# A change to a kernel

A Trainium2 kernel in Tile. Each change is traced through the code before it is run; then its result is given, and at the end why.

## The inputs

From the reference program:

~~~python
D_MODEL = 1024
BATCH = 1
SEQ = 1024
DEPTH = 2
GRID_W = 64
N_HEADS = 16
N_KV_HEADS = 4
HEAD_DIM = D_MODEL // N_HEADS
GROUP = N_HEADS // N_KV_HEADS
Q_BLOCK = 128
ROPE_THETA = 10000.0
ATTN_QKV = N_HEADS * HEAD_DIM + 2 * N_KV_HEADS * HEAD_DIM
GLA_HEADS = 4
GLA_DK = D_MODEL // 2 // GLA_HEADS
GLA_DV = D_MODEL // GLA_HEADS
GLA_QK = GLA_HEADS * GLA_DK
GLA_V = GLA_HEADS * GLA_DV
GATE_RANK = 16
GATE_TAU = 16.0
GLA_CHUNK = 64
GLA_IN = 2 * GLA_QK + 2 * GLA_V + 2 * GATE_RANK
D_FF = 4 * D_MODEL
N_MIXERS = 2
N_ATTN = (DEPTH + 1) // 2
N_GLA = DEPTH // 2
EPS = 1e-6
kernel_name = 'hybrid_gqa_axialrope_bigla_sqrelu'
_drawn_inputs = setup_inputs
def setup_inputs(seed: int = 0) -> dict:
    key = jax.random.key(seed)
    ks = jax.random.split(key, 16)
    nrm = lambda k, shape, fan_in: jax.random.normal(k, shape, jnp.float32) * (fan_in ** -0.5)
    gain = lambda k, shape: 1.0 + 0.05 * jax.random.normal(k, shape, jnp.float32)
    return {
        'x': jax.random.normal(ks[0], (BATCH, SEQ, D_MODEL), jnp.float32),
        'norm_mix': gain(ks[1], (DEPTH, D_MODEL)),
        'norm_mlp': gain(ks[2], (DEPTH, D_MODEL)),
        'attn_w_qkv': nrm(ks[3], (N_ATTN, D_MODEL, ATTN_QKV), D_MODEL),
        'attn_q_norm': gain(ks[4], (N_ATTN, HEAD_DIM)),
        'attn_k_norm': gain(ks[5], (N_ATTN, HEAD_DIM)),
        'attn_w_o': nrm(ks[6], (N_ATTN, N_HEADS * HEAD_DIM, D_MODEL), N_HEADS * HEAD_DIM),
        'gla_w_in': nrm(ks[7], (N_GLA, D_MODEL, GLA_IN), D_MODEL),
        'gla_w_gate_up': nrm(ks[8], (N_GLA, 2, GATE_RANK, GLA_QK), GATE_RANK),
        'gla_b_gate': 0.1 * jax.random.normal(ks[9], (N_GLA, 2, GLA_QK), jnp.float32),
        'gla_out_norm': gain(ks[10], (N_GLA, GLA_DV)),
        'gla_w_o': nrm(ks[11], (N_GLA, GLA_V, D_MODEL), GLA_V),
        'mlp_w_in': nrm(ks[12], (DEPTH, D_MODEL, D_FF), D_MODEL),
        'mlp_w_out': nrm(ks[13], (DEPTH, D_FF, D_MODEL), D_FF),
        'final_norm': gain(ks[14], (D_MODEL,)),
    }
def setup_inputs(seed=0):
    import zlib
    import numpy as np
    out = dict(_drawn_inputs(seed))
    spreads = {}
    factors = {'attn_q_norm': 8.0, 'attn_k_norm': 8.0, 'gla_b_gate': 3.001, 'gla_out_norm': 2.938}
    for name, (base, spread) in spreads.items():
        noise = np.random.default_rng([zlib.crc32(name.encode()), seed]).standard_normal(out[name].shape)
        drawn = base * np.exp(spread * noise) if base else spread * noise
        out[name] = __import__('jax').numpy.asarray(drawn.astype(out[name].dtype))
    for name, factor in factors.items():
        out[name] = (out[name] * factor).astype(out[name].dtype)
    return out
~~~

## The kernel

This version passes the check below.

~~~python
from contextlib import ExitStack
from functools import partial
import concourse.bass as bass
import concourse.tile as tile
from concourse import mybir
from concourse.masks import make_identity
F32 = mybir.dt.float32
F32R = mybir.dt.float32r
AF = mybir.ActivationFunctionType
ALU = mybir.AluOpType
AX = mybir.AxisListType
PSUM = bass.MemoryType.PSUM
DRAM = bass.MemoryType.DRAM
P = 128
D = 1024
S = 1024
KT = D // P
HN = S // 2
HALF = (slice(0, HN), slice(HN, S))
EPS = 1e-6
FF = 4096
NFT = FF // P
FG = 2
NCH = S // P
TW = 132
LEAD = 22
LAG = 3
C_MIX0, C_MLP0, C_MIX1, C_MLP1, C_FIN, C_QA, C_QB, C_KA, C_KB, C_OUT, NCOL = 0, 8, 16, 24, 32, 40, 41, 42, 43, 44, 46
def trunk_kernel(tc, xT, wqk, wv, wo, win0, wout0, gqk, gv, gr, gz, gate, gwo, win1, wout1, cols, rope, cmat, yT):
    nc = tc.nc
    def pool_of(stack, name, bufs=1, side=None):
        return stack.enter_context(tc.tile_pool(name=name, bufs=bufs, side=side, reuse_waits="tile"))
    with ExitStack() as top:
        const = pool_of(top, "const")
        wraw = pool_of(top, "wraw", 2)
        wpool = pool_of(top, "wpool", 3)
        big = pool_of(top, "big", 16)
        tmp = pool_of(top, "tmp")
        psum = top.enter_context(tc.tile_pool(name="psum", bufs=1, space=PSUM))
        dram = top.enter_context(tc.tile_pool(name="dram", bufs=1, space=DRAM))
        nc.scalar.preload_act_table_set("natural_log_exp_and_others")
        colt = const.tile([P, NCOL], F32, name="colt")
        nc.sync.dma_start(out=colt, in_=cols)
        gneg = const.tile([P, NCOL], F32, name="gneg")
        nc.vector.tensor_scalar_mul(gneg, colt, -0.5)
        ident = const.tile([P, P], F32, name="ident")
        make_identity(nc, ident)
        ones_f = const.tile([P, P], F32, name="ones_f")
        nc.vector.memset(ones_f, 1.0)
        ones = const.tile([P, P], F32R, name="ones")
        nc.scalar.copy(out=ones, in_=ones_f)
        epst = const.tile([P, 1], F32, name="epst")
        nc.vector.memset(epst, EPS)
        PS_BUFS = {"a": 4, "b": 2, "c": 2}
        def bank(tag):
            return psum.tile([P, HN], F32, tag=tag, name="ps_" + tag, bufs=PS_BUFS[tag])
        def split(hi, lo, src, leng=None):
            nc.scalar.copy(out=hi, in_=src)
            (leng or nc.vector).tensor_tensor(out=lo, in0=src, in1=hi.bitcast(F32), op=ALU.subtract)
        def load_w(src, pool=None, tag="w"):
            raw = wraw.tile([P, D], F32, tag="raw", name="raw")
            nc.sync.dma_start(out=raw, in_=src)
            pl = pool or wpool
            wh = pl.tile([P, D], F32R, tag=tag + "h", name=tag + "h")
            wl = pl.tile([P, D], F32R, tag=tag + "l", name=tag + "l")
            split(wh, wl, raw)
            return wh, wl
        def mm3(ps, wh, wl, xh, xl, start, stop):
            nc.tensor.matmul(ps, wh, xh, start=start, stop=False)
            nc.tensor.matmul(ps, wh, xl, start=False, stop=False)
            nc.tensor.matmul(ps, wl, xh, start=False, stop=stop)
        def proj(tag, w, x, half):
            ps = bank(tag)
            for k in range(KT):
                ks = slice(k * P, k * P + P)
                mm3(ps, w[0][:, ks], w[1][:, ks], x[0][k][half], x[1][k][half], k == 0, k == KT - 1)
            return ps
        def halves(n):
            return [[None, None] for _ in range(n)]
        def newton(x, eps, out=None):
            r0 = tmp.tile([P, HN], F32, tag="rs_r", name="rs_r")
            nc.scalar.activation(out=r0, in_=x, func=AF.Ln, bias=epst)
            nc.scalar.activation(out=r0, in_=r0, func=AF.Exp, scale=-0.5)
            t = tmp.tile([P, HN], F32, tag="rs_t", name="rs_t")
            nc.vector.tensor_tensor(out=t, in0=r0, in1=r0, op=ALU.mult)
            nc.vector.scalar_tensor_tensor(out=t, in0=x, scalar=eps, in1=t, op0=ALU.add, op1=ALU.mult)
            out = t if out is None else out
            nc.vector.scalar_tensor_tensor(out=out, in0=t, scalar=-3.0, in1=r0, op0=ALU.add, op1=ALU.mult)
            return out
        class SumSquares:
            def __init__(self, eng):
                self.eng, self.acc = eng, None
            def add(self, part):
                sq = tmp.tile([P, HN], F32, tag="sq", name="sq", bufs=2)
                nc.scalar.activation(out=sq, in_=part, func=AF.Square)
                if self.acc is not None:
                    self.eng.tensor_tensor(out=sq, in0=self.acc, in1=sq, op=ALU.add)
                self.acc = sq
            def parts(self):
                ah = tmp.tile([P, HN], F32R, tag="sqh", name="sqh")
                al = tmp.tile([P, HN], F32R, tag="sql", name="sql")
                split(ah, al, self.acc)
                self.acc = ah, al
            def total(self, mat):
                if not isinstance(self.acc, tuple):
                    self.parts()
                ps = bank("c")
                nc.tensor.matmul(ps, mat, self.acc[0], start=True, stop=False)
                nc.tensor.matmul(ps, mat, self.acc[1], start=False, stop=True)
                return ps
            def rms(self, n, out=None):
                x = tmp.tile([P, HN], F32, tag="rs_x", name="rs_x")
                nc.scalar.activation(out=x, in_=self.total(ones), func=AF.Copy, scale=1.0 / n)
                return newton(x, EPS, out)
        def gain_split(h, g, xh, xl, k, half, sums):
            xh[k][half] = big.tile([P, HN], F32R, tag="hi", name="xh")
            xl[k][half] = big.tile([P, HN], F32R, tag="lo", name="xl")
            gk = colt[:, g + k : g + k + 1]
            nc.scalar.activation(out=xh[k][half], in_=h, func=AF.Copy, scale=gk)
            sums.add(h)
            nc.vector.scalar_tensor_tensor(out=xl[k][half], in0=h, scalar=gk, in1=xh[k][half].bitcast(F32), op0=ALU.mult, op1=ALU.subtract)
        def by_token(r, half, rt):
            ps = bank("c")
            for i in range(4):
                nc.tensor.transpose(ps[:, i * P : i * P + P], r[:, i * P : i * P + P], ident)
            nc.scalar.activation(out=rt[:, half * 4 : half * 4 + 4], in_=ps.rearrange("p (a b) -> p a b", b=P)[:, :, 0], func=AF.Copy, scale=-0.5)
        kv_dram = dram.tile([4, P, S], F32, name="kv_dram")
        q_dram = [dram.tile([4, P, S], F32, name=f"q_dram{t}") for t in range(4)]
        with ExitStack() as at:
            right = at.enter_context(ExitStack())
            ph0 = at.enter_context(ExitStack())
            pool = pool_of(ph0, "ph0")
            xh, xl, xr = halves(KT), halves(KT), halves(KT)
            rx = pool.tile([P, 2, HN], F32, name="rx")
            rx2 = pool.tile([P, 2, HN], F32, name="rx2")
            rt = const.tile([P, NCH], F32, name="rt")
            xstack = at.enter_context(ExitStack())
            xpool = pool_of(xstack, "xpool", 16)
            wk = [load_w(wqk[8])]
            for half in range(2):
                for k in range(KT):
                    xr[k][half] = xpool.tile([P, HN], F32, tag="xr", name="xr")
                    nc.sync.dma_start(out=xr[k][half], in_=xT[k][:, HALF[half]])
                if half == 0:
                    wk.append(load_w(wqk[9]))
            for half in range(2):
                sums = SumSquares(nc.vector)
                for k in range(KT):
                    gain_split(xr[k][half], C_MIX0, xh, xl, k, half, sums)
                sums.rms(D, rx[:, half])
                nc.scalar.activation(out=rx2[:, half], in_=rx[:, half], func=AF.Square, scale=0.0625)
                by_token(rx[:, half], half, rt)
            x = (xh, xl)
            xstack.close()
            apool = pool_of(right, "apool", side="right")
            va = apool.tile([P, NCH, 2, 3, 64], F32R, name="va")
            vb = apool.tile([P, NCH, 2, 3, 64], F32R, name="vb")
            kp = pool_of(right, "kp", 2, side="right")
            qps = [pool_of(right, "qp", 1, side="right")]
            sp = pool_of(right, "sp", 2, side="right")
            kst, q1, q2, mx = {}, {}, {}, {}
            def load_k(g):
                a = kp.tile([P, S], F32R, tag="k1", name="k1")
                b = kp.tile([65, S], F32R, tag="k2", name="k2")
                rows = slice(g * 32, g * 32 + 32)
                for i in range(4):
                    nc.sync.dma_start(out=a[i * 32 : i * 32 + 32].bitcast(F32), in_=kv_dram[i, rows])
                for i in range(2):
                    nc.sync.dma_start(out=b[i * 32 : i * 32 + 32].bitcast(F32), in_=kv_dram[i, rows])
                nc.scalar.activation(out=b[64:65], in_=a[64:65].bitcast(F32), func=AF.Copy, scale=0.0, bias=1.0)
                kst[g] = (a, b)
            def load_q(h):
                qp = qps[min(h % 3, 1)]
                a = qp.tile([P, S], F32R, tag="q1", name="q1")
                b = qp.tile([65, S], F32R, tag="q2", name="q2")
                src, rows = q_dram[h // 4], slice((h % 4) * 32, (h % 4) * 32 + 32)
                for i in range(4):
                    nc.sync.dma_start(out=a[i * 32 : i * 32 + 32].bitcast(F32), in_=src[i % 2, rows])
                for i in range(2):
                    nc.sync.dma_start(out=b[i * 32 : i * 32 + 32].bitcast(F32), in_=src[2 + i, rows])
                q1[h], q2[h] = a, b
                mx[h] = sp.tile([P, 16], F32, tag="mx", name="mx")
            def max_step(h, i):
                c, half = i // 2, i % 2
                ps = bank("b")
                nc.tensor.matmul(ps, q1[h][:, c * P : c * P + P], kst[h // 4][0][:, HALF[half]], start=True, stop=True)
                nc.vector.tensor_reduce(out=mx[h][:, half * 8 + c : half * 8 + c + 1], in_=ps, axis=AX.X, op=ALU.max, negate=True)
            def max_end(h):
                m = mx[h]
                nc.vector.tensor_tensor(out=m[:, :8], in0=m[:, :8], in1=m[:, 8:], op=ALU.min)
                pt = bank("b")
                nc.tensor.transpose(pt[:8, :P], m[:, :8], ident)
                row = sp.tile([8, P], F32R, tag="row", name="row")
                nc.scalar.copy(out=row, in_=pt[:8, :P])
                nc.sync.dma_start(out=q2[h][64:65].rearrange("p (a b) -> p a b", a=8).bitcast(F32), in_=row.bitcast(F32))
            tabs = pool.tile([P, 2, S], F32, name="tabs")
            blk = pool.tile([P, P], F32R, name="blk")
            nc.sync.dma_start(out=tabs, in_=rope[:, : 2 * S].rearrange("p (a b) -> p a b", a=2))
            blk_f = pool.tile([P, HN], F32, tag="t2", name="blk_f")[:, :P]
            nc.sync.dma_start(out=blk_f, in_=rope[:, 2 * S :])
            nc.scalar.copy(out=blk, in_=blk_f)
            def qk_tile(t, w=None):
                w = w or [load_w(wqk[2 * t]), load_w(wqk[2 * t + 1])]
                ga, gb = (C_KA, C_KB) if t == 4 else (C_QA, C_QB)
                for half in range(2):
                    pab = [proj("a", w[i], x, half) for i in range(2)]
                    rope_end()
                    sums = SumSquares(nc.vector)
                    for ps in pab:
                        sums.add(ps)
                    ab = []
                    for ps, g, nm in ((pab[0], ga, "qa"), (pab[1], gb, "qb")):
                        u = pool.tile([P, HN], F32, tag=nm, name=nm)
                        nc.scalar.activation(out=u, in_=ps, func=AF.Copy, scale=colt[:, g : g + 1])
                        ab.append(u)
                    sums.parts()
                    rope_late.append(partial(rotate, t, half, sums, *ab))
            rope_late = []
            def rope_end():
                if rope_late:
                    rope_late.pop()()
            def rotate(t, half, sums, a, b):
                sl = HALF[half]
                xq = tmp.tile([P, HN], F32, tag="rs_x", name="rs_x")
                nc.vector.tensor_tensor(out=xq, in0=sums.total(blk), in1=rx2[:, half], op=ALU.mult)
                r = newton(xq, EPS)
                nc.vector.tensor_tensor(out=r, in0=r, in1=rx[:, half], op=ALU.mult)
                cc, ss = tabs[:, 0, sl], tabs[:, 1, sl]
                for i, (u, v, op) in enumerate(((a, b, ALU.subtract), (b, a, ALU.add))):
                    t1 = pool.tile([P, HN], F32, tag="t1", name="t1", bufs=2)
                    t2 = pool.tile([P, HN], F32, tag="t2", name="t2")
                    (nc.gpsimd if i else nc.vector).tensor_tensor(out=t1, in0=u, in1=cc, op=ALU.mult)
                    nc.gpsimd.tensor_tensor(out=t2, in0=v, in1=ss, op=ALU.mult)
                    nc.vector.tensor_tensor(out=t1, in0=t1, in1=t2, op=op)
                    nc.vector.scalar_tensor_tensor(out=t1, in0=t1, scalar=(0.25 if t == 4 else 0.03125), in1=r, op0=ALU.mult, op1=ALU.mult)
                    hi = pool.tile([P, HN], F32R, tag=f"qo{i}", name="qoh")
                    lo = pool.tile([P, HN], F32R, tag=f"qo{2 + i}", name="qol")
                    split(hi, lo, t1)
                    dst = kv_dram if t == 4 else q_dram[t]
                    nc.sync.dma_start(out=dst[i, :, sl], in_=hi.bitcast(F32))
                    nc.sync.dma_start(out=dst[2 + i, :, sl], in_=lo.bitcast(F32))
            def v_tiles():
                wvv = [load_w(wv[i]) for i in range(2)]
                for c in range(NCH):
                    if c == 2:
                        rope_end()
                        ph0.close()
                    ps = bank("a")
                    half, cs = c // 4, slice((c % 4) * P, (c % 4) * P + P)
                    for k in range(KT):
                        ns = slice((k % 4) * 256, (k % 4) * 256 + 256)
                        mm3(ps[:, :256], xh[k][half][:, cs], xl[k][half][:, cs], wvv[k // 4][0][:, ns], wvv[k // 4][1][:, ns], k == 0, k == KT - 1)
                    pv = ps[:, :256].rearrange("p (a b d) -> p a b d", a=2, b=2)
                    for i in range(2):
                        nc.scalar.activation(out=va[:, c, i, ::2], in_=pv[:, i], func=AF.Copy, scale=rt[:, c : c + 1])
                        nc.vector.scalar_tensor_tensor(out=vb[:, c, i, ::2], in0=pv[:, i], scalar=rt[:, c : c + 1], in1=va[:, c, i, ::2].bitcast(F32), op0=ALU.mult, op1=ALU.subtract)
            qk_tile(4, wk)
            qk_tile(0)
            fill = ones_f[:, None, :64].to_broadcast([P, NCH * 2, 64])
            nc.gpsimd.tensor_copy(out=va[:, :, :, 1].rearrange("p c a d -> p (c a) d"), in_=fill)
            nc.gpsimd.tensor_scalar_mul(vb[:, :, :, 1].rearrange("p c a d -> p (c a) d"), fill, 0.0)
            qk_tile(1)
            qk_tile(2)
            qk_tile(3)
            load_k(0)
            load_q(0)
            for i in range(16):
                max_step(0, i)
            max_end(0)
            v_tiles()
            oh, ol = halves(KT), halves(KT)
            pp = pool_of(at, "pp", 4)
            qps.append(pool_of(at, "qp2", 2))
            queue = []
            def scores(h, half, c):
                g, cs, sl = h // 4, slice(c * P, c * P + P), HALF[half]
                ps = bank("a")
                nc.tensor.matmul(ps, kst[g][0][:, cs], q1[h][:, sl], start=True, stop=False)
                nc.tensor.matmul(ps, kst[g][1][:, cs], q2[h][:, sl], start=False, stop=True)
                p = pp.tile([P, HN], F32, tag="p", name="p", bufs=3)
                phh = pp.tile([P, HN], F32R, tag="ph", name="ph")
                pll = pp.tile([P, HN], F32R, tag="pl", name="pl")
                nc.scalar.activation(out=phh, in_=ps, func=AF.Exp)
                nc.scalar.activation(out=p, in_=ps, func=AF.Exp)
                (nc.vector if c % 2 == 0 else nc.gpsimd).tensor_tensor(out=pll, in0=p, in1=phh.bitcast(F32), op=ALU.subtract)
                queue.append((h, half, c, phh, pll))
            def values():
                h, half, c, phh, pll = queue.pop(0)
                g = h // 4
                if c == 0:
                    out_bank[0] = bank("c")
                po = out_bank[0]
                two = slice(g % 2, g % 2 + 2)
                mm3(po, va[:, c, g // 2, two].rearrange("p a d -> p (a d)"), vb[:, c, g // 2, two].rearrange("p a d -> p (a d)"),
                    phh, pll, c == 0, c == NCH - 1)
                if c < NCH - 1:
                    return
                if h % 2 == 0:
                    oh[h // 2][half] = big.tile([P, HN], F32R, tag="hi", name="oh")
                    ol[h // 2][half] = big.tile([P, HN], F32R, tag="lo", name="ol")
                dst_h, dst_l = oh[h // 2][half], ol[h // 2][half]
                r0 = tmp.tile([P, HN], F32, tag="rs_r", name="r0")
                tt = tmp.tile([P, HN], F32, tag="rs_t", name="tt")
                top_, bot = slice(0, 64), slice(64, P)
                orow, srow = (bot, top_) if g % 2 else (top_, bot)
                nc.scalar.activation(out=r0[srow], in_=po[srow], func=AF.Ln)
                nc.scalar.activation(out=r0[srow], in_=r0[srow], func=AF.Exp, scale=-1.0)
                nc.vector.tensor_tensor(out=tt[srow], in0=po[srow], in1=r0[srow], op=ALU.mult)
                nc.vector.scalar_tensor_tensor(out=tt[orow], in0=tt[srow], scalar=-2.0, in1=r0[srow], op0=ALU.add, op1=ALU.mult)
                nc.vector.scalar_tensor_tensor(out=r0[orow], in0=po[orow], scalar=-1.0, in1=tt[orow], op0=ALU.mult, op1=ALU.mult)
                rows = bot if h % 2 else top_
                nc.scalar.copy(out=dst_h[rows], in_=r0[orow])
                src = r0
                if rows != orow:
                    nc.scalar.copy(out=tt[rows], in_=r0[orow])
                    src = tt
                nc.vector.tensor_tensor(out=dst_l[rows], in0=src[rows], in1=dst_h[rows].bitcast(F32), op=ALU.subtract)
            out_bank = [None]
            unit = 16
            for step in range(256):
                h = step // 16
                scores(h, step // 8 % 2, step % 8)
                while unit < min(256, step + LEAD):
                    n, i = unit // 16, unit % 16
                    if i == 0:
                        if n % 4 == 0:
                            load_k(n // 4)
                        load_q(n)
                    max_step(n, i)
                    if i == 15:
                        max_end(n)
                    unit += 1
                if len(queue) > LAG:
                    values()
            while queue:
                values()
            right.close()
        h_dram = dram.tile([KT, P, S], F32, name="h_dram")
        def layer_rest(w, src, o, gcol, win, wout, last):
            with ExitStack() as ph:
                nn = pool_of(ph, "nn")
                hp = pool_of(ph, "hp")
                pool = pool_of(ph, "mlpp", 3)
                ht = halves(KT)
                x = halves(KT), halves(KT)
                rm = [None, None]
                def mid_norm(half, sums):
                    rm[half] = sums.rms(D, wpool.tile([P, HN], F32, tag="ro", name="rm", bufs=2))
                late = None
                for half in range(2):
                    sums = SumSquares(nc.vector if half else nc.gpsimd)
                    for m in range(KT):
                        if late and m == 4:
                            mid_norm(*late)
                        wm = load_w(w[m])
                        xr = nn.tile([P, HN], F32, tag="xn", name="xr", bufs=2)
                        nc.sync.dma_start(out=xr, in_=src[m][:, HALF[half]])
                        ps = proj("a", wm, o, half)
                        h = ht[m][half] = hp.tile([P, HN], F32, name=f"h{m}_{half}")
                        nc.vector.tensor_tensor(out=h, in0=ps, in1=xr, op=ALU.add)
                        gain_split(h, gcol, *x, m, half, sums)
                    late = half, sums
                w1, hid = {}, {}
                def hidden(f, half):
                    if half == 0:
                        w1[f] = load_w(win[f])
                        hid[f] = [pool.tile([P, S], F32R, tag=t, name=t) for t in ("hh", "hl")]
                    sl = HALF[half]
                    ps = proj("a", w1[f], x, half)
                    r = nn.tile([P, HN], F32, tag="xn", name="r", bufs=2)
                    nc.vector.scalar_tensor_tensor(out=r, in0=ps, scalar=0.0, in1=rm[half], op0=ALU.max, op1=ALU.mult)
                    sq = nn.tile([P, HN], F32, tag="r2", name="r2", bufs=2)
                    nc.scalar.activation(out=sq, in_=r, func=AF.Square, scale=0.5)
                    split(hid[f][0][:, sl], hid[f][1][:, sl], sq)
                todo = [(0, 0), (1, 0), (2, 0), (0, 1), (1, 1), (2, 1)] + [(f, half) for f in range(3, NFT) for half in range(2)]
                for f0 in range(0, NFT, FG):
                    while todo and todo[0][0] < f0 + FG or (f0 + FG - 1, 1) in todo:
                        if late and todo[0] == (0, 1):
                            mid_norm(*late)
                            late = None
                        hidden(*todo.pop(0))
                    ws = [load_w(wout[f], pool, "v") for f in range(f0, f0 + FG)]
                    final = f0 + FG == NFT
                    if final:
                        xo, ro = (halves(KT), halves(KT)), [None, None]
                    for half in range(2):
                        sl = HALF[half]
                        sums = SumSquares(nc.vector if last else nc.gpsimd)
                        for m in range(KT):
                            if final and half and m == 5 and not last:
                                norm_of(0, late)
                            ms = slice(m * P, m * P + P)
                            ps = bank("a" if final and m % 3 < 2 else "b")
                            for i in range(FG):
                                mm3(ps, ws[i][0][:, ms], ws[i][1][:, ms], hid[f0 + i][0][:, sl], hid[f0 + i][1][:, sl], i == 0, i == FG - 1)
                            h = ht[m][half]
                            nc.vector.tensor_tensor(out=h, in0=ps, in1=h, op=ALU.add)
                            if final and last:
                                sums.add(h)
                            elif final:
                                gain_split(h, C_MIX1, *xo, m, half, sums)
                                nc.sync.dma_start(out=h_dram[m][:, sl], in_=h)
                        early, late = late, sums
                        def norm_of(half, sums):
                            ro[half] = sums.rms(D, wpool.tile([P, HN], F32, tag="ro", name="ro", bufs=2))
                if last:
                    norm_of(0, early)
                    norm_of(1, late)
                    for half in range(2):
                        for k in range(KT):
                            h = ht[k][half]
                            nc.scalar.activation(out=h, in_=h, func=AF.Copy, scale=gneg[:, C_FIN + k : C_FIN + k + 1])
                            (nc.gpsimd if k % 3 == 2 else nc.vector).tensor_tensor(out=h, in0=h, in1=ro[half], op=ALU.mult)
                            nc.sync.dma_start(out=yT[k][:, HALF[half]], in_=h)
                return xo, ro, partial(norm_of, 1, late)
        x, rg, norm_end = layer_rest(wo, xT, (oh, ol), C_MLP0, win0, wout0, False)
        og_dram = dram.tile([2, KT, P, S], F32, name="og_dram")
        with ExitStack() as ph:
            xh, xl = x
            g1 = pool_of(ph, "g1")
            gc = pool_of(ph, "gc")
            g2 = pool_of(ph, "g2", 2)
            cm = gc.tile([P, 2 * TW + 2 * P], F32, name="cm")
            nc.sync.dma_start(out=cm, in_=cmat)
            tmat = cm[:, : 2 * TW].rearrange("p (d n) -> p d n", d=2)
            mask = cm[:, 2 * TW : 2 * TW + P].bitcast(mybir.dt.uint32)
            diag = cm[:, 2 * TW + P :]
            zt = gc.tile([33, S], F32, name="zt")
            rt = gc.tile([P, NCH], F32, name="rt")
            nc.vector.memset(zt[32:33], 1.0)
            def log_sigmoid(ps, out=None):
                e = g2.tile([P, HN], F32, tag="ls_e", name="ls_e")
                nc.scalar.activation(out=e, in_=ps, func=AF.Abs)
                nc.scalar.activation(out=e, in_=e, func=AF.Exp, scale=-1.0)
                nc.scalar.activation(out=e, in_=e, func=AF.Ln, bias=1.0)
                o = e if out is None else out
                nc.vector.scalar_tensor_tensor(out=o, in0=ps, scalar=0.0, in1=e, op0=ALU.min, op1=ALU.subtract)
                return o
            def in_proj(hd, wz=None, late=None):
                gt = g2.tile([33, 256], F32, tag="gt", name="gt", bufs=1)
                nc.sync.dma_start(out=gt, in_=gate[:, hd])
                kt = g2.tile([P, S], F32, tag="kt", name="kt")
                qt = g2.tile([P, S], F32, tag="qt", name="qt", bufs=1)
                wk = load_w(gqk[2 * hd + 1])
                wq = load_w(gqk[2 * hd]) if wz else None
                def feat(t, w, half, scale, n=P):
                    nc.vector.scalar_tensor_tensor(
                        out=t[:n, HALF[half]], in0=proj("b", w, x, half)[:n], scalar=-0.5 * scale, in1=rg[half][:n],
                        op0=ALU.mult, op1=ALU.mult)
                for half in range(2):
                    if wz:
                        if half:
                            norm_end()
                        feat(zt, wz, half, 1.0, 32)
                        feat(qt, wq, half, P ** -0.5)
                    feat(kt, wk, half, 1.0)
                    if half == 0 and late:
                        late()
                if wz:
                    for half in range(2):
                        by_token(rg[half], half, rt)
                lg = g1.tile([P, NCH, 256], F32, tag="lg", name="lg")
                def logits(c):
                    ps = bank("b")
                    for i in range(2):
                        nc.tensor.matmul(ps[:, i * 256 : i * 256 + 256], zt[:, (c + i) * P : (c + i + 1) * P], gt, start=True, stop=True)
                    log_sigmoid(ps, lg[:, c : c + 2].rearrange("p a b -> p (a b)"))
                wvv = [load_w(gv[2 * hd + i]) for i in range(2)]
                v = g2.tile([P, NCH, 256], F32, tag="v", name="v")
                for c in range(NCH - 1, -1, -1):
                    half, cs = c // 4, slice((c % 4) * P, (c % 4) * P + P)
                    if c % 2:
                        logits(c - 1)
                    ps = bank("b")
                    for k in range(KT):
                        ns = slice((k % 4) * 256, (k % 4) * 256 + 256)
                        mm3(ps[:, :256], xh[k][half][:, cs], xl[k][half][:, cs], wvv[k // 4][0][:, ns], wvv[k // 4][1][:, ns], k == 0, k == KT - 1)
                    nc.scalar.activation(out=v[:, c], in_=ps[:, :256], func=AF.Copy, scale=rt[:, c : c + 1])
                if not wz:
                    wq = load_w(gqk[2 * hd])
                    for half in range(2):
                        feat(qt, wq, half, P ** -0.5)
                return qt, kt, lg, v
            def silu_r(hd):
                sr = []
                for e in range(2):
                    w = load_w(gr[2 * hd + e])
                    t = g1.tile([P, S], F32, tag=f"sr{e}", name=f"sr{e}")
                    for half in range(2):
                        ps = proj("b", w, x, half)
                        y = t[:, HALF[half]]
                        nc.vector.scalar_tensor_tensor(out=y, in0=ps, scalar=-0.5, in1=rg[half], op0=ALU.mult, op1=ALU.mult)
                        ls = log_sigmoid(y)
                        nc.scalar.activation(out=ls, in_=ls, func=AF.Exp)
                        nc.vector.tensor_tensor(out=y, in0=y, in1=ls, op=ALU.mult)
                    sr.append(t)
                return sr
            def sweep_back(qt, kt, lg, v):
                qe = g1.tile([P, NCH, 2, P], F32, tag="qe", name="qe")
                am = g1.tile([P, NCH, P], F32, tag="am", name="am")
                sb_ = g1.tile([P, NCH, 256], F32, tag="sb", name="sb")
                kf = g1.tile([P, NCH, P], F32, tag="kf", name="kf")
                ex = g1.tile([P, NCH, 2, 4], F32, tag="ex", name="ex")
                st = None
                for c in range(NCH - 1, -1, -1):
                    cs = slice(c * P, c * P + P)
                    pb = bank("a")
                    for d in range(2):
                        nc.tensor.matmul(pb[:, d * TW : d * TW + TW], lg[:, c, d * P : d * P + P], tmat[:, d], start=True, stop=True)
                    b = pb[:, : 2 * TW].rearrange("p (d n) -> p d n", d=2)
                    nc.scalar.activation(out=ex[:, c], in_=b[:, :, P:], func=AF.Exp)
                    e1 = g2.tile([P, 2, P], F32, tag="e1", name="e1")
                    e2 = g2.tile([P, 2, P], F32, tag="e2", name="e2")
                    nc.scalar.activation(out=e2, in_=b[:, :, :P], func=AF.Exp, scale=-1.0)
                    nc.scalar.activation(out=e1, in_=b[:, :, :P], func=AF.Exp)
                    ke = g2.tile([P, 2, P], F32, tag="ke", name="ke")
                    nc.vector.tensor_tensor(out=ke, in0=e2, in1=kt[:, None, cs].to_broadcast([P, 2, P]), op=ALU.mult)
                    nc.vector.tensor_tensor(out=qe[:, c], in0=e1, in1=qt[:, None, cs].to_broadcast([P, 2, P]), op=ALU.mult)
                    pa = bank("a")
                    for d in range(2):
                        nc.tensor.transpose(pa[:, 256 + d * P : 384 + d * P], ke[:, d], ident)
                    for d in range(2):
                        nc.tensor.matmul(pa[:, d * P : d * P + P], ke[:, d], qe[:, c, d], start=True, stop=True)
                    kn = g2.tile([P, P], F32, tag="kn", name="kn")
                    nc.scalar.copy(out=kn, in_=pa[:, 384:])
                    if c < NCH - 1:
                        nc.scalar.copy(out=kf[:, c], in_=pa[:, 256:384])
                    nc.scalar.copy(out=am[:, c], in_=pa[:, :P])
                    nc.vector.copy_predicated(am[:, c], mask, pa[:, P : 2 * P])
                    nc.gpsimd.tensor_tensor(out=am[:, c], in0=am[:, c], in1=diag, op=ALU.mult)
                    if c < NCH - 1:
                        nc.vector.tensor_scalar(out=sb_[:, c], in0=st, scalar1=ex[:, c, 1, 0:1], scalar2=None, op0=ALU.mult)
                    if c > 0:
                        pk = bank("a")
                        nc.tensor.matmul(pk[:, :256], kn, v[:, c], start=True, stop=True)
                        n = g2.tile([P, 256], F32, tag="st", name="st")
                        nc.scalar.activation(out=n, in_=pk[:, :256], func=AF.Copy, scale=ex[:, c, 1, 1:2])
                        if st is not None:
                            nc.vector.scalar_tensor_tensor(out=n, in0=st, scalar=ex[:, c, 1, 2:3], in1=n, op0=ALU.mult, op1=ALU.add)
                        st = n
                return qe, am, sb_, kf, ex
            def gate_out(hd, half, sr, po):
                sl = HALF[half]
                sums = SumSquares(nc.vector)
                for e in range(2):
                    sums.add(po[e])
                r = sums.rms(256)
                for e in range(2):
                    y = tmp.tile([P, HN], F32, tag="sq", name="y", bufs=2)
                    nc.vector.scalar_tensor_tensor(out=y, in0=po[e], scalar=gneg[:, C_OUT + e : C_OUT + e + 1], in1=r, op0=ALU.mult, op1=ALU.mult)
                    nc.vector.tensor_tensor(out=y, in0=y, in1=sr[e][:, sl], op=ALU.mult)
                    if hd == 3:
                        k = 2 * hd + e
                        gh[k][half] = big.tile([P, HN], F32R, tag="hi", name="og")
                        gl[k][half] = big.tile([P, HN], F32R, tag="lo", name="og")
                        split(gh[k][half], gl[k][half], y)
                        continue
                    yh = tmp.tile([P, HN], F32R, tag="sqh", name="yh")
                    yl = tmp.tile([P, HN], F32R, tag="sql", name="yl")
                    split(yh, yl, y)
                    nc.sync.dma_start(out=og_dram[0, 2 * hd + e, :, sl], in_=yh.bitcast(F32))
                    nc.sync.dma_start(out=og_dram[1, 2 * hd + e, :, sl], in_=yl.bitcast(F32))
            def sweep_out(hd, v, sr, qe, am, sb_, kf, ex):
                st, late = None, None
                for half in range(2):
                    po = [bank("a") for _ in range(2)]
                    for ci in range(4):
                        if late and ci == 2:
                            late()
                        c = half * 4 + ci
                        if c < NCH - 1:
                            pk = bank("c")
                            nc.tensor.matmul(pk[:, :256], kf[:, c], v[:, c], start=True, stop=True)
                        if st is not None:
                            sf = g2.tile([P, 256], F32, tag="sf", name="sf", bufs=1)
                            nc.vector.tensor_scalar(out=sf, in0=st, scalar1=ex[:, c, 0, 0:1], scalar2=None, op0=ALU.mult)
                        for e in range(2):
                            es = slice(e * P, e * P + P)
                            o = po[e][:, ci * P : ci * P + P]
                            nc.tensor.matmul(o, v[:, c, es], am[:, c], start=True, stop=False)
                            if c < NCH - 1:
                                nc.tensor.matmul(o, sb_[:, c, es], qe[:, c, 1], start=False, stop=st is None)
                            if st is not None:
                                nc.tensor.matmul(o, sf[:, es], qe[:, c, 0], start=False, stop=True)
                        if c < NCH - 1:
                            n = g2.tile([P, 256], F32, tag="stf", name="stf")
                            nc.scalar.activation(out=n, in_=pk[:, :256], func=AF.Copy, scale=ex[:, c, 0, 1:2])
                            if st is not None:
                                nc.vector.scalar_tensor_tensor(out=n, in0=st, scalar=ex[:, c, 0, 2:3], in1=n, op0=ALU.mult, op1=ALU.add)
                            st = n
                    late = partial(gate_out, hd, half, sr, po)
                return late
            cur = in_proj(0, load_w(gz))
            late = None
            gh, gl = halves(KT), halves(KT)
            for hd in range(4):
                qt, kt, lg, v = cur
                core = sweep_back(qt, kt, lg, v)
                sr = silu_r(hd)
                if hd == 3:
                    for half in range(2):
                        for k in range(6):
                            for i, dst, tag in ((0, gh, "hi"), (1, gl, "lo")):
                                dst[k][half] = big.tile([P, HN], F32R, tag=tag, name="og")
                                nc.sync.dma_start(out=dst[k][half].bitcast(F32), in_=og_dram[i, k, :, HALF[half]])
                late = sweep_out(hd, v, sr, *core)
                if hd + 1 < 4:
                    cur = in_proj(hd + 1, late=late)
                else:
                    late()
        layer_rest(gwo, h_dram, (gh, gl), C_MLP1, win1, wout1, True)
def _layout(inp):
    import numpy as np
    f = lambda a: np.ascontiguousarray(np.asarray(a, dtype=np.float32))
    g = lambda n: np.asarray(inp[n])
    def tiles(w):
        m = w.shape[1] // P
        return f(w.reshape(KT, P, m, P).transpose(2, 1, 0, 3).reshape(m, P, D))
    def moving(w):
        return f(w.reshape(2, 4, P, 256).transpose(0, 2, 1, 3).reshape(2, P, D))
    out = {"xT": f(g("x")[0].T.reshape(KT, P, S))}
    w = g("attn_w_qkv")[0]
    a, i = np.meshgrid(np.arange(2), np.arange(16), indexing="ij")
    dim = (a * 32 + i).reshape(-1)
    cq = []
    for t in range(4):
        for part in (0, 16):
            cq.append(np.concatenate([(4 * t + j) * 64 + dim + part for j in range(4)]))
    for part in (0, 16):
        cq.append(np.concatenate([1024 + j * 64 + dim + part for j in range(4)]))
    out["wqk"] = tiles(w[:, np.concatenate(cq)])
    out["wv"] = moving(w[:, 1280:])
    out["wo"] = tiles(g("attn_w_o")[0])
    out["win0"] = tiles(g("mlp_w_in")[0])
    out["wout0"] = f(g("mlp_w_out")[0].reshape(NFT, P, D))
    gi = g("gla_w_in")[0]
    out["gqk"] = tiles(gi[:, np.concatenate([np.arange(P) + o + hd * P for hd in range(4) for o in (0, 512)])])
    out["gv"] = f(np.concatenate([moving(gi[:, 1024 + hd * 256 : 1280 + hd * 256]) for hd in range(4)]))
    out["gr"] = tiles(gi[:, 2048:3072])
    z = np.zeros((D, P), np.float32)
    z[:, :32] = gi[:, 3072:]
    out["gz"] = tiles(z)[0]
    gu, bg = g("gla_w_gate_up")[0], g("gla_b_gate")[0]
    gate = np.zeros((33, 4, 2, P), np.float32)
    for d in range(2):
        gate[d * 16 : d * 16 + 16, :, d] = gu[d].reshape(16, 4, P)
        gate[32, :, d] = bg[d].reshape(4, P)
    out["gate"] = f(gate.reshape(33, 4, 256))
    out["gwo"] = tiles(g("gla_w_o")[0])
    out["win1"] = tiles(g("mlp_w_in")[1])
    out["wout1"] = f(g("mlp_w_out")[1].reshape(NFT, P, D))
    cols = np.zeros((P, NCOL), np.float32)
    for c, v in ((C_MIX0, g("norm_mix")[0]), (C_MLP0, g("norm_mlp")[0]), (C_MIX1, g("norm_mix")[1]),
                 (C_MLP1, g("norm_mlp")[1]), (C_FIN, g("final_norm")), (C_OUT, g("gla_out_norm")[0])):
        cols[:, c : c + len(v) // P] = v.reshape(-1, P).T
    for c, v in ((C_QA, g("attn_q_norm")[0]), (C_KA, g("attn_k_norm")[0])):
        cols[:, c] = np.tile(v[dim], 4)
        cols[:, c + 1] = np.tile(v[dim + 16], 4)
    out["cols"] = cols
    inv = (10000.0 ** (-np.arange(0, 32, 2, dtype=np.float64) / 32)).astype(np.float32)
    t = np.arange(S)
    ang = np.stack([inv[:, None] * (t // 64).astype(np.float32), inv[:, None] * (t % 64).astype(np.float32)])
    ang = np.tile(ang.reshape(32, S), (4, 1)).astype(np.float64)
    blk = np.kron(np.eye(4), np.ones((32, 32)))
    out["rope"] = f(np.concatenate([np.cos(ang), np.sin(ang), blk], 1))
    j, t = np.meshgrid(np.arange(P), np.arange(P), indexing="ij")
    jj = np.arange(P)[:, None]
    full = np.ones((P, 1))
    cf = np.concatenate([(j <= t) * 1.0 - (j <= 63), jj <= 63, jj > 63, full, full], 1) / 16
    cb = np.concatenate([(j >= t) * 1.0 - (j >= 64), jj >= 64, jj < 64, full, full], 1) / 16
    mask = (j > t).astype(np.uint32).view(np.float32)
    out["cmat"] = np.ascontiguousarray(np.concatenate([f(cf), f(cb), mask, f(1.0 + np.eye(P))], 1))
    return out
_OUT = (KT, P, S)
def kernel(**inputs):
    import numpy as _np
    import concourse.bacc as _bacc
    import concourse.tile as _tile
    from concourse import mybir as _mybir
    from concourse.bass_utils import run_bass_kernel_spmd as _run
    nc = _bacc.Bacc("TRN2", target_bir_lowering=False, num_devices=1)
    arrays, args = {}, []
    for name, a in _layout(inputs).items():
        arrays[f"in_{name}_dram"] = a
        args.append(nc.dram_tensor(f"in_{name}_dram", a.shape, _mybir.dt.from_np(a.dtype), kind="ExternalInput").ap())
    args.append(nc.dram_tensor("out_dram", _OUT, F32, kind="ExternalOutput").ap())
    with _tile.TileContext(nc) as tc:
        trunk_kernel(tc, *args)
    r = _run(nc, [arrays], core_ids=[0])
    return _np.ascontiguousarray(r.results[0]["out_dram"].reshape(D, S).T).reshape(1, S, D)
~~~

## The check

Each version is built for the chip and then run in the instruction-level simulator with its race detector on. The run must end, and the outputs must be finite and agree with the reference within bounds. A version can fail by a data race, a semaphore race, a deadlock, NaN or inf, wrong values, a read of memory that it has not written, or a refusal by the build. The simulator fills memory that was never written with NaN and refuses most reads of bytes that still belong to an earlier tile. Tile gives a tile its slot at its first write; tiles of one tag take their slots in the order in which the code first writes them, while other ready work may be reordered; a deadlock over slots is found when the kernel is built. The race detector takes semaphore waits and drains, with what follows from them, as order. Queue order serves between TensorE's matmuls and transposes, except in the row-tile case below; on another engine it does not order a compute instruction's write after an earlier compute instruction's read, whatever the distance. It also counts as data races, when nothing orders them, two engines on one PSUM bank and 32-partition quadrant, reads included; two matmuls from different row tiles of one tiling mode into one bank and quadrant; and two Pool instructions in which different Q7 cores both read or both write the same 16 partitions, the cores being counted from each operand's start partition. A wait on an engine's compute instruction covers its earlier compute instructions. Most reads of SBUF or PSUM bytes last written under another tensor's name are refused, padding included.

## Change 1, to the kernel above

~~~diff
--- before.py
+++ after.py
@@ -90,15 +90,15 @@
         class SumSquares:
             def __init__(self, eng):
                 self.eng, self.acc = eng, None
-            def add(self, part):
-                sq = tmp.tile([P, HN], F32, tag="sq", name="sq", bufs=2)
+            def add(self, part, sq=None):
+                sq = sq or tmp.tile([P, HN], F32, tag="sq", name="sq", bufs=2)
                 nc.scalar.activation(out=sq, in_=part, func=AF.Square)
                 if self.acc is not None:
                     self.eng.tensor_tensor(out=sq, in0=self.acc, in1=sq, op=ALU.add)
                 self.acc = sq
-            def parts(self):
-                ah = tmp.tile([P, HN], F32R, tag="sqh", name="sqh")
-                al = tmp.tile([P, HN], F32R, tag="sql", name="sql")
+            def parts(self, ah=None, al=None):
+                ah = ah or tmp.tile([P, HN], F32R, tag="sqh", name="sqh")
+                al = al or tmp.tile([P, HN], F32R, tag="sql", name="sql")
                 split(ah, al, self.acc)
                 self.acc = ah, al
             def total(self, mat):
@@ -112,12 +112,13 @@
                 x = tmp.tile([P, HN], F32, tag="rs_x", name="rs_x")
                 nc.scalar.activation(out=x, in_=self.total(ones), func=AF.Copy, scale=1.0 / n)
                 return newton(x, EPS, out)
-        def gain_split(h, g, xh, xl, k, half, sums):
+        def gain_split(h, g, xh, xl, k, half, sums=None):
             xh[k][half] = big.tile([P, HN], F32R, tag="hi", name="xh")
             xl[k][half] = big.tile([P, HN], F32R, tag="lo", name="xl")
             gk = colt[:, g + k : g + k + 1]
             nc.scalar.activation(out=xh[k][half], in_=h, func=AF.Copy, scale=gk)
-            sums.add(h)
+            if sums:
+                sums.add(h)
             nc.vector.scalar_tensor_tensor(out=xl[k][half], in0=h, scalar=gk, in1=xh[k][half].bitcast(F32), op0=ALU.mult, op1=ALU.subtract)
         def by_token(r, half, rt):
             ps = bank("c")
@@ -144,14 +145,22 @@
                 if half == 0:
                     wk.append(load_w(wqk[9]))
             for half in range(2):
-                sums = SumSquares(nc.vector)
                 for k in range(KT):
-                    gain_split(xr[k][half], C_MIX0, xh, xl, k, half, sums)
-                sums.rms(D, rx[:, half])
+                    gain_split(xr[k][half], C_MIX0, xh, xl, k, half)
+            x = (xh, xl)
+            xsums = [SumSquares(nc.gpsimd) for _ in range(2)]
+            def x_squares(half):
+                for k in range(KT):
+                    xsums[half].add(xr[k][half], xr[k][half])
+                xsums[half].parts(*[pool.tile([P, HN], F32R, tag=f"qo{2 * half + i}", name="xsq") for i in range(2)])
+            def x_norm(half):
+                xsums[half].rms(D, rx[:, half])
                 nc.scalar.activation(out=rx2[:, half], in_=rx[:, half], func=AF.Square, scale=0.0625)
-                by_token(rx[:, half], half, rt)
-            x = (xh, xl)
+            x_squares(0)
+            x_squares(1)
             xstack.close()
+            hooks = [lambda: None, partial(x_norm, 0), partial(x_norm, 1)]
+            hooks += [partial(by_token, rx[:, half], half, rt) for half in range(2)]
             apool = pool_of(right, "apool", side="right")
             va = apool.tile([P, NCH, 2, 3, 64], F32R, name="va")
             vb = apool.tile([P, NCH, 2, 3, 64], F32R, name="vb")
@@ -204,6 +213,8 @@
                 ga, gb = (C_KA, C_KB) if t == 4 else (C_QA, C_QB)
                 for half in range(2):
                     pab = [proj("a", w[i], x, half) for i in range(2)]
+                    if hooks:
+                        hooks.pop(0)()
                     rope_end()
                     sums = SumSquares(nc.vector)
                     for ps in pab:
@@ -242,9 +253,14 @@
             def v_tiles():
                 wvv = [load_w(wv[i]) for i in range(2)]
                 for c in range(NCH):
-                    if c == 2:
+                    if c == 1:
                         rope_end()
                         ph0.close()
+                    for i in range(3 * c - 6, 3 * c - 3):
+                        if 0 <= i < 16:
+                            max_step(0, i)
+                        if i == 15:
+                            max_end(0)
                     ps = bank("a")
                     half, cs = c // 4, slice((c % 4) * P, (c % 4) * P + P)
                     for k in range(KT):
@@ -264,9 +280,6 @@
             qk_tile(3)
             load_k(0)
             load_q(0)
-            for i in range(16):
-                max_step(0, i)
-            max_end(0)
             v_tiles()
             oh, ol = halves(KT), halves(KT)
             pp = pool_of(at, "pp", 4)
~~~

### Trace

1. The diff, hunk by hunk.
- `SumSquares.add` and `parts` accept caller-supplied tiles; the tags "sq", "sqh", "sql" remain the default.
- `gain_split` skips the square when `sums` is None.
- The x norm is split up. `x_squares` squares in place in the 16 `xr` tiles (xpool), adds on GpSimd, and splits into `pool` tags qo0..qo3 under the name "xsq". `x_norm` and `by_token` become five hooks.
- `qk_tile` pops one hook per half, between the two `proj("a")` calls and `rope_end()`. The hooks use PSUM tag "c", tmp tags rs_x, rs_r, rs_t, and `rx`, `rx2`, `rt`.
- `v_tiles` runs `rope_end()` and `ph0.close()` at c == 1, and holds the head 0 `max_step` and `max_end` calls (PSUM tag "b", `mx`, `q2`).
- The head 0 max loop before `v_tiles()` is removed.

2. Truth tests. `sq or tmp.tile(...)` and `ah or ...` take the truth value of a tile. The tile class is not printed, so nothing is concluded from this. `if sums:` tests a `SumSquares`, which defines neither `__len__` nor `__bool__`, so the later callers still add.

3. In-place squares. Is `xr[k][half]` overwritten before `gain_split` has read it? Both reads are traced first: the ScalarE copy into `xh` and the VectorE `scalar_tensor_tensor(out=xl..., in0=h, ...)`. The Square write comes later in program order on the same tile, and Tile draws the write-after-read edges. At k=0 acc becomes xr0 = x0². At k=1 xr1 = x1², then GpSimd writes xr1 = xr0 + xr1. At k=7 xr7 holds the sum over all eight. No later code reads `xr` as x: the residual in `layer_rest` is loaded again from `xT`. The sum equals the old one.

4. GpSimd legality. The adds are fp32 `tensor_tensor` with every operand in SBUF, which respects the rule in the Trainium skill, GPSIMD Engine Reference, that this engine has no PSUM access. All operands are [128, 512] from partition 0, so each Q7 core reads only the 16 partitions it wrote itself, and the cross-core warning of that page does not bite. Each add follows a ScalarE Square and the previous add through tile dependencies.

5. `xstack.close()`. The last readers of xpool are the two `split` calls in `parts`, traced inside `x_squares(0)` and `x_squares(1)` before the close. After `parts`, `self.acc` is the pair of xsq tiles in `pool`, which lives until `ph0.close()`. No xpool tile is named after the close.

6. Space. `pool` already carried qo0..qo3 as [128, 512] F32R tiles of 2 KiB per partition, and xsq has the same shape, dtype and single slot. These tags are now first used while xpool is open, 8 KiB earlier if pools grow on demand. At that point apool (24 KiB), kp (16 KiB) and qp (8 KiB) are not yet open, so the peak lies later and is unchanged.

7. Hook order against readers of `rx` and `rx2`.
- qk_tile(4) half 0: empty hook; `rope_end` finds nothing; rotate(4,0) is queued.
- qk_tile(4) half 1: `x_norm(0)` writes `rx[:, 0]` and `rx2[:, 0]`, then rotate(4,0) reads them.
- qk_tile(0) half 0: `x_norm(1)`, then rotate(4,1) reads half 1.
- qk_tile(0) half 1: `by_token` half 0 writes `rt[:, 0:4]`.
- qk_tile(1) half 0: `by_token` half 1 writes `rt[:, 4:8]`.
`rt` is first read in `v_tiles`. Every read has its writer ahead of it.

8. Slots of qo0..qo3. Half 0 holds qo0 and qo1 until the two matmuls in `x_norm(0)`; half 1 holds qo2 and qo3 until `x_norm(1)`. `rotate` takes `qo{i}` and `qo{2 + i}`, so rotate(4,0) at i=0 needs qo0, which is free, and qo2, which xsq of half 1 still holds. Its readers, the matmuls of `x_norm(1)`, are traced one qk half later. The `lo` write therefore waits on instructions later in the code. Whether that closes depends on what those matmuls need.

9. What the matmuls of `x_norm(1)` need. They read `ones` and xsq, both written long before, and they write a `bank("c")` tile. Tag "c" has 2 slots, first written in code order: c0 for `x_norm(0)`, c1 for `sums.total(blk)` in rotate(4,0), c2 for `x_norm(1)`. c2 needs the slot of c0, released by the ScalarE copy into rs_x in `x_norm(0)`, which depends on nothing blocked. c1 is written once sqh and sql of (4,0) exist, which is before rotate. So these matmuls can be issued ahead of the blocked `lo` write, since other ready work may be reordered. The qo2 and qo3 slots are then released by those two reads alone.

10. Is there a cycle through the other tags? The rest of `x_norm(1)` needs rs_x (released after `newton` in rotate(4,0)), rs_r, and rs_t, which is `r` of rotate(4,0) and is read until the i=1 `scalar_tensor_tensor`. That i=1 chain uses the second t1 slot (`bufs=2`) and t2, and does not depend on the `lo` write of i=0. The projections of qk_tile(0) half 0 sit between in code on TensorE. They need "a" slots 0 and 1, freed by the Squares and qa/qb copies of (4,0), so they do not block either. The qa/qb copies for (4,1) wait on rotate's multiplies, which precede the splits. No wait leads back from the matmuls on xsq to the `lo` tiles, and the slot graph is acyclic.

11. `ph0.close()` at c == 1. `rope_end()` runs rotate(3,1), the last user of `pool`, directly before the close, as it did at c == 2. No later line names a `pool` tile, and `rt` lives in `const`. `load_q(0)` reads `q_dram[0]`, complete after qk_tile(1) half 0; `load_k(0)` reads `kv_dram`, complete earlier.

12. Max steps in `v_tiles`. c=0 gives i = -6..-4 and c=1 gives -3..-1, all skipped. c=2 gives 0..2, c=4 gives 6..8, c=6 gives 12..14, c=7 gives 15..17. At i=15 `max_step(0, 15)` runs first, then `max_end(0)`; 16 and 17 do nothing. All 16 columns of `mx[0]` are written before the `min`. These calls use tag "b" banks while the V groups use tag "a", and each call falls between two complete groups, so no accumulation is cut. The DMA into `q2[0][64:65]` is traced before `scores(0, ...)` reads it. The removed loop carried no explicit waits.

13. Weighing. The values, indices and space all close. The one real risk is the `lo` write into qo2 and qo3 in rotate(4,0), which waits on readers traced later; a build that fixed TensorE and VectorE order badly would report a deadlock. The wait is closed by `nc.tensor.matmul(ps, mat, self.acc[0], ...)` and its partner in `x_norm(1)`, which need the slot of c0 and c1 written first. The forecast is a pass, with deadlock at build as the runner-up.

Verdict before the run: it passes the check (chance of passing: 62 in 100).

### Result

The version passed the check.

## Why change 1 passed

A near version deadlocked:

~~~text
DeadlockException: Deadlock detected!
Tile sq_238 (needed by I-239, InstActivation from kernel.py::95) is waiting for a slot of tag 'sq' (without tag= or offset=, a tile's tag is its name) of pool 'tmp' (bufs=2); all of that tag's slots are held by sq_233, sq_236.
Tile ps_a_472 (needed by I-473, InstMatmult from kernel.py::69) is waiting for a slot of tag 'a' of pool 'psum' (bufs=4); all of that tag's slots are held by ps_a_280, ps_a_305, ps_a_343, ps_a_368.
Tile wh_705 (needed by I-707, InstTensorCopy from kernel.py::58) is waiting for a slot of tag 'wh' (without tag= or offset=, a tile's tag is its name) of pool 'wpool' (bufs=3); all of that tag's slots are held by wh_462, wh_468, wh_699.
[cut]
~~~

From that version to this one:

~~~diff
--- before.py
+++ after.py
@@ -91,13 +91,13 @@
             def __init__(self, eng):
                 self.eng, self.acc = eng, None
-            def add(self, part):
-                sq = tmp.tile([P, HN], F32, tag="sq", name="sq", bufs=2)
+            def add(self, part, sq=None):
+                sq = sq or tmp.tile([P, HN], F32, tag="sq", name="sq", bufs=2)
                 nc.scalar.activation(out=sq, in_=part, func=AF.Square)
                 if self.acc is not None:
                     self.eng.tensor_tensor(out=sq, in0=self.acc, in1=sq, op=ALU.add)
                 self.acc = sq
-            def parts(self):
-                ah = tmp.tile([P, HN], F32R, tag="sqh", name="sqh")
-                al = tmp.tile([P, HN], F32R, tag="sql", name="sql")
+            def parts(self, ah=None, al=None):
+                ah = ah or tmp.tile([P, HN], F32R, tag="sqh", name="sqh")
+                al = al or tmp.tile([P, HN], F32R, tag="sql", name="sql")
                 split(ah, al, self.acc)
                 self.acc = ah, al
@@ -152,5 +152,6 @@
             def x_squares(half):
                 for k in range(KT):
-                    xsums[half].add(xr[k][half])
+                    xsums[half].add(xr[k][half], xr[k][half])
+                xsums[half].parts(*[pool.tile([P, HN], F32R, tag=f"qo{2 * half + i}", name="xsq") for i in range(2)])
             def x_norm(half):
                 xsums[half].rms(D, rx[:, half])
@@ -259,4 +260,6 @@
                         if 0 <= i < 16:
                             max_step(0, i)
+                        if i == 15:
+                            max_end(0)
                     ps = bank("a")
                     half, cs = c // 4, slice((c % 4) * P, (c % 4) * P + P)
~~~

The change moves `x_norm` into hooks inside `qk_tile`, so both x sums stay live while the first projections run. The weak place is where those sums are parked.

In the near version `xsums[half].add(xr[k][half])` takes tag "sq" with `bufs=2`, and nothing reads a finished accumulator until `parts()` inside `x_norm`. After 8 adds half 0's accumulator holds one slot. Half 1's first square takes the other, and its second square needs a third. Tiles of one tag are first written in code order (a rule of the check), so "sqh" goes first to `sums.parts()` in `qk_tile(4)`, whose own "sq" tiles queue behind the blocked one; `x_norm(0)` cannot free its slot. The message fits: `sq_238` waits while `sq_233` and `sq_236` hold both slots, likely those three tiles. The "a" and "wh" waits likely follow, since `sums.add(ps)` cannot read the banks.

`xsums[half].add(xr[k][half], xr[k][half])` keeps x out of "sq", and `parts(...)` parks the sums in qo0..qo3. The original kernel was protected by `sums.rms(D, rx[:, half])` directly after each half. The new wait, `lo` of rotate(4,0) on qo2 and qo3, ends with the matmuls in `x_norm(1)`, which need the "c" slot freed in `x_norm(0)` and c1 written first. Not run on the chip.

The trace in hindsight. Steps 9 and 10 decided it: the matmuls on xsq need the first "c" slot and c1 written first, and neither waits on the `lo` tiles. Step 3 checked the in-place sum for value and order but never named the "sq" slot cycle it prevents. Step 10's sentence on the "a" slots holds: there are four, two per half. Its "rotate's multiplies, which precede the splits" is not true of both passes: the multiplies of i=1 come after the split of i=0 in the code, but they need nothing from it, so the conclusion stands. The pass settles step 2's doubt on tile truth values and step 13's deadlock doubt. Step 6 rested on a guess about how pools grow.

To carry over. When a reduction's consumer is deferred past other code, list each tag its accumulator still holds, count the held slots against `bufs`, and check that the releasing read does not queue behind a later tile of any shared tag that itself waits for a held slot.
